# A change to a kernel

A Trainium2 kernel in raw Bass. Each change is traced through the code before it is run; then its result is given, and at the end why.

## The inputs

From the reference program:

~~~python
D_MODEL = 1024
BATCH = 1
SEQ = 256
DEPTH = 1
CONV_C = 1024
CONV_W = 31
FOX_HEADS = 16
FOX_HD = 64
FOX_W = FOX_HEADS * FOX_HD
Q_BLOCK = 128
IN_SPLITS = (CONV_C, CONV_C, FOX_W, FOX_W, FOX_W, FOX_HEADS, D_MODEL, D_MODEL)
IN_COLS = sum(IN_SPLITS)
PEER_HEADS = 8
PEER_NKEYS = 128
PEER_EXPERTS = PEER_NKEYS * PEER_NKEYS
PEER_DK = 256
PEER_TOPK = 16
PEER_CHUNK = 128
EPS = 1e-6
NEG = -1e30
MEM_LEN = 256
MIX_WIDTH = 768
N_BRANCHES = 3
RNN_BLOCKS = 8
RNN_BLOCK = MIX_WIDTH // RNN_BLOCKS
RNN_CONV = 4
LRU_C = 8.0
GLA_HEADS = 4
GLA_DK = MIX_WIDTH // 2 // GLA_HEADS
GLA_DV = MIX_WIDTH // GLA_HEADS
GLA_LOW_RANK = 16
GLA_NORMALIZER = 16.0
GLA_CHUNK = 64
MEM_HEADS = 4
MEM_HEAD_DIM = MIX_WIDTH // MEM_HEADS
D_FF = 3 * D_MODEL
FFN_CONV = 3
IN_SPLITS_2 = (MIX_WIDTH, GLA_HEADS * GLA_DK, GLA_HEADS * GLA_DK, GLA_HEADS * GLA_DV,
             GLA_HEADS * GLA_DV, GLA_LOW_RANK, MEM_HEADS * MEM_HEAD_DIM, N_BRANCHES * D_MODEL)
N_IN = sum(IN_SPLITS_2)
def setup_inputs(seed=0):
    out = dict(first_inputs(seed))
    for name, value in second_inputs(seed + 1).items():
        if name != "x":
            out[name + "_2"] = value
    return out
def setup_inputs(seed=0):
    import zlib
    import numpy as np
    out = dict(_drawn_inputs(seed))
    spreads = {}
    factors = {'norm_mix_2': 3.541,
     'rnn_conv_b_2': 23.264,
     'rg_b_a_2': 200.0,
     'rg_b_x_2': 64.0,
     'gla_b_decay_2': 21.751,
     'gla_norm_2': 8.0,
     'mem_norm_2': 8.0,
     'norm_ffn_2': 12.233,
     'ffn_conv_b_2': 24.776,
     'final_norm_2': 23.399}
    for name, (base, spread) in spreads.items():
        noise = np.random.default_rng([zlib.crc32(name.encode()), seed]).standard_normal(out[name].shape)
        drawn = base * np.exp(spread * noise) if base else spread * noise
        out[name] = __import__('jax').numpy.asarray(drawn.astype(out[name].dtype))
    for name, factor in factors.items():
        out[name] = (out[name] * factor).astype(out[name].dtype)
    return out
~~~

## The kernel

This version passes the check below. Parts that the changes do not touch are left out, as marked.

~~~python
from contextlib import ExitStack
import math
import numpy as np
import concourse.bass as bass
from concourse import mybir
F32 = mybir.dt.float32
F32R = mybir.dt.float32r
BF16 = mybir.dt.bfloat16
F16 = mybir.dt.float16
U32 = mybir.dt.uint32
ALU = mybir.AluOpType
ACT = mybir.ActivationFunctionType
AX = mybir.AxisListType
P = 128
# ... lines 15 to 20 left out
TILE = 1024
RAW = 2
BANKS = 4
# ... lines 24 to 42 left out
GCHUNK = 64
# ... lines 44 to 69 left out
class Chunk:
    def __init__(self, index, raw, bank, split):
        self.index = index
        self.raw = raw
        self.bank = bank
        self.split = split
# ... lines 76 to 79 left out
def plan_chunks():
    plan, order = {}, []
    landings, holder, bank_uses = {}, {}, [0] * BANKS
    banked_so_far, splits, tenant = 0, 0, 0
    def section(name, count, banked=True, split=True, tiles=(0, 1), transfers=1):
        nonlocal banked_so_far, splits, tenant
        plan[name] = []
        for _ in range(count):
            c = Chunk(len(order), len(order) % RAW, banked_so_far % BANKS, splits if split else None)
            for v in tiles:
                at = (c.raw, v)
# ... lines 91 to 98 left out
            if split:
                splits += 1
                tenant = c.index + 1
            order.append(c)
            plan[name].append(c)
    for j in range(4):
        section(f"conv_in{j}", 2)
    section("f", 1, split=False, tiles=(1,))
    for name in ("q", "k", "v", "ga", "gb"):
        section(name, 4)
    for name in ("conv_out", "fox_out", "mix_out"):
        section(name, 4)
    section("peer_q", 8)
    section("keys", 1, banked=False, split=False)
    section("u", P // 2)
    section("ev", P // 2, banked=False)
    section("mem_k", 3)
    section("mem_v", 3)
    section("z_rnn", 3)
    section("dec", 1, split=False, tiles=(1,))
    for name, count in (("zqk", 3), ("zv", 3), ("zmq", 3), ("gate0", 4), ("zg", 3), ("branch0", 4),
                        ("gate2", 4), ("branch2", 4), ("gate1", 4), ("branch1", 4), ("out2", 4)):
        section(name, count, transfers=3 if name.startswith("branch") else 1)
    section("up", KF)
    section("down", 3 * 4, banked=False)
    return plan, order
def build(nc, t):
    plan, order = plan_chunks()
    ctx = ExitStack()
    with ctx:
        def sb(name, shape, dt=F32):
            return ctx.enter_context(nc.sbuf_tensor(name, shape, dt))
        def sem(name):
            return ctx.enter_context(nc.semaphore(name))
        gemm = [ctx.enter_context(nc.psum_tensor(f"gemm{i}", [P, 512], F32)) for i in range(BANKS)]
        aux = [ctx.enter_context(nc.psum_tensor(f"aux{i}", [P, 512], F32)) for i in range(4)]
# ... lines 135 to 142 stand in the diff
        sb("ahead_of_h", [P, 8])
        h_hi = sb("h_hi", [P, KD, T], F32R)
        with nc.sbuf_tensor("mem_sq", [P, KD, T], F32) as mem_sq:
            pass
        h_lo = sb("h_lo", [P, KD, T], F32R)
        sb("behind_h", [P, 8])
        std = sb("std", [P, T])
        rstd = sb("rstd", [P, T])
        params = sb("params", [P, NPAR])
        ones = sb("ones", [P, P])
        ident = sb("ident", [P, P])
        zeros = sb("zeros", [P, P], BF16)
        iota = sb("iota", [P, P])
        keep = sb("keep", [P, T])
        epsc = sb("epsc", [P, 1])
        root = sb("root", [P, 1])
        with nc.sbuf_tensor("small", [P, 15 * T], F32) as small:
            pass
        mem_lo = sb("mem_lo", [P, KD, T], F32R)
        sb("small_rest", [P, 7 * T])
        with nc.sbuf_tensor("big", [P, P * T], F32) as big:
            pass
        y_hi = sb("y_hi", [P, KD, T], F32R)
        y_lo = sb("y_lo", [P, KD, T], F32R)
        m_lo = sb("m_lo", [P, KD, T], F32R)
        f_hi = sb("f_hi", [P, KF, T], F32R)
        f_lo = sb("f_lo", [P, KF, T], F32R)
        x_hi = sb("x_hi", [P, KD, T], F32R)
        x_lo = sb("x_lo", [P, KD, T], F32R)
        AT_M, AT_X, AFTER_X = (n * KD * T for n in (2, 9, 11))
# ... lines 173 to 238 left out
        a_hi, a_lo = [act_parts[:, i:i + 4, :].rearrange("p (c v) t -> p c v t", c=2) for i in (0, 4)]
# ... lines 240 to 279 left out
        third = [slice(n * KD, (n + 1) * KD) for n in range(3)]
# ... lines 281 to 299 left out
        hi_ready = [sem(f"hi_ready{v}") for v in range(2)]
        lo_ready = [sem(f"lo_ready{v}") for v in range(2)]
# ... lines 302 to 305 left out
        (params_in, consts, gained, ffn_scaled, squared, paired, sumsq, stdev, rstd_done, normed, h_ready, h_rounded, h_split,
# ... lines 307 to 310 left out
         ob_ready, mix_ready) = [sem(n) for n in (
# ... lines 312 to 316 left out
             "ob_ready mix_ready").split()]
        (keys_scored, keys_moved, topk_done, gate_exp, gates_ready, routed_psum, routed,
         mem_rounded, mem_split, a_rounded, a_split, x2_done, experts_done, experts_turned) = [sem(n) for n in (
             "keys_scored keys_moved topk_done gate_exp gates_ready routed_psum routed "
             "mem_rounded mem_split a_rounded a_split x2_done experts_done experts_turned").split()]
# ... lines 322 to 326 left out
        (mem_in, rg_in, wdec_in, pads2, rnn_conv, rg_psum, rg_moved, lam_abs, lam_exp, lam_ln, lam_ready,
         la_ready, a_ready, tanh_ready, w_ready, root_ready, ig_used, rnn_done,
         dec_psum, gla_y, gla_abs, gla_soft, gla_sum, gla_exp, gla_qk, kend_psum, kend_moved,
         gla_scored, gla_scores_moved, gla_masked, states_psum, states_done, o_psum, o_squared,
         o_sumsq, o_std, out_b_done, sg_sig, gate0_on,
         outa_rounded, outa_split, outb_rounded, outb_split, outc_rounded, outc_split,
         m_rounded, m_split, a_folded,
         ms_psum, ms_max, ms_exp, ms_probs, mpT_psum, mpT_moved, mo_psum, mo_moved, merge_done,
         ffn_first, ffn_conv, ffn_gelu, ffn_act, ffn_rounded, ffn_split, x4_done, stored) = [sem(n) for n in (
             "mem_in rg_in wdec_in pads2 rnn_conv rg_psum rg_moved lam_abs lam_exp lam_ln lam_ready "
             "la_ready a_ready tanh_ready w_ready root_ready ig_used rnn_done "
             "dec_psum gla_y gla_abs gla_soft gla_sum gla_exp gla_qk kend_psum kend_moved "
             "gla_scored gla_scores_moved gla_masked states_psum states_done o_psum o_squared "
             "o_sumsq o_std out_b_done sg_sig gate0_on "
             "outa_rounded outa_split outb_rounded outb_split outc_rounded outc_split "
             "m_rounded m_split a_folded "
             "ms_psum ms_max ms_exp ms_probs mpT_psum mpT_moved mo_psum mo_moved merge_done "
             "ffn_first ffn_conv ffn_gelu ffn_act ffn_rounded ffn_split x4_done stored").split()]
        N_CONSTS = 15
        Y_STEPS = (4, 6)
        beside_heads = [(name, i, v) for name in ("gb", "conv_out") for i in range(4) for v in range(2)]
        MQ_TILES = (0, 1, 2, 4, 5, 6)
        def par(name, col=0, rows=P, n=1):
            c = PCOL[name] + col
            return params[0:rows, c:c + n]
        def by_k(tile, m, rows=P, n=KD):
            return tile[0:rows, 0:n * m].rearrange("p (k m) -> p k m", m=m)
        def taken(eng, c, it=0):
            eng.wait_ge(tile_done[1], it * BANKS + (c.index + 1))
# ... lines 356 to 361 stand in the diff
                    eng.wait_ge(hi_ready[v], c.split + 1)
                    if c.tenant:
                        eng.wait_ge(tile_done[v], c.tenant)
                else:
                    eng.wait_ge(hi_ready[v], it * BANKS + (c.split + 1))
                    eng.wait_ge(tile_done[v], it * BANKS + c.index)
                if c.index in packed:
                    hi, lo = by_k(w_hi[v], P), by_k(w_lo[v], P)
                    eng.tensor_tensor(lo[:, :, 0:C96], by_k(raw[c.raw][v], C96), hi[:, :, 0:C96], ALU.subtract)
# ... lines 371 to 377 stand in the diff
        packed = {c.index: (s, 2 * i) for s, name in enumerate(PACKED) for i, c in enumerate(plan[name])}
        def packed_source(name, n):
            if name == "zqk":
                name, n = ("zq", n) if n < GH else ("zk", n - GH)
            return t[f"w_{name}"][n]
        def spare_columns(n):
            return spare[:, n // 3, :, n % 3 * SPILL:(n % 3 + 1) * SPILL]
        floats = {c.index: TILE for c in order}
        FOLD = P - C96
        folded = {c.index for name in ("branch0", "branch1", "branch2") for c in plan[name]}
        floats.update({n: KB * P for n in folded})
        def fold(tile, j):
            return tile[C96:P, j:KB:KB // 2, :], slice(j * FOLD, (j + 1) * FOLD)
        ITS = P // (2 * BANKS)
        HALF = P // 4
        OPEN_PEER, OPEN_UP = 1, 4
        g_parts = (f_hi[:, 2 * KD:3 * KD, :], f_lo[:, 0:KD, :])
        MEM_NORM = 2 * HALF - 3 * BANKS
        ROUTED = 5
        NORM_WAIT = 16
        block = ctx.enter_context(nc.Block())
        @block.sync
        def _(sp):
            for n in range(4):
                part = slice(2 * n, 2 * n + 2)
                sp.dma_start(xres[:, part, :], t["xT"].rearrange("(k p) t -> p k t", p=P)[:, part, :]).then_inc(x_in[n], 16)
            sp.dma_start(params[:, :], t["params"]).then_inc(params_in, 16)
            def load(c, v, src):
                last = c.last[v]
                if last is not None and last.split is not None:
                    sp.wait_ge(lo_ready[v], last.split + 1)
                elif last is not None:
                    sp.wait_ge(tile_done[v], last.index + 1)
                rows, n = src.shape
                if c.index in folded:
                    tile = raw[c.raw][v]
                    sp.dma_start(tile[0:C96, 0:KB * P], src[:, 0:KB * P]).then_inc(landed[c.raw][v], 16)
                    for b in range(2):
# ... lines 416 to 418 left out
                        sp.dma_start(dst, src_b).then_inc(landed[c.raw][v], 16)
                    return
                sp.dma_start(raw[c.raw][v][0:rows, 0:n], src).then_inc(landed[c.raw][v], 16)
            def load_packed(name, c, v, n):
                s = PACKED.index(name)
                if n % 3 == 0:
                    if s:
                        last = plan[PACKED[s - 1]][(n + 2) // 2]
                        sp.wait_ge(lo_ready[n % 2], last.split + 1)
# ... lines 428 to 430 left out
            def looped(name):
# ... lines 432 to 434 left out
                with sp.Fori(1, len(plan[name]) // BANKS) as it:
                    for s in range(BANKS):
                        c = plan[name][s]
                        for v in range(2):
                            sp.wait_ge(lo_ready[v], it * BANKS + (c.split - RAW + 1))
                            src = t[f"w_{name}"][bass.ds(it * 2 * BANKS + (2 * s + v), 1), :, :]
                            sp.dma_start(raw[c.raw][v][:, :], src.rearrange("i p n -> p (i n)")
                                         ).then_inc(landed[c.raw][v], 16)
            for name, chunks in plan.items():
                if name in ("u", "ev", "up"):
                    looped(name)
                    continue
                for i, c in enumerate(chunks):
                    for n, v in enumerate(c.landing):
# ... lines 449 to 457 left out
            for n in range(4):
                part = slice(2 * n, 2 * n + 2)
# ... lines 460 to 463 left out
        def _(pool):
# ... lines 465 to 484 left out
            def sections(first, last):
                for c in order[plan[first][0].index:plan[last][-1].index + 1]:
                    if c.split is not None:
                        subtract(pool, c, n=floats[c.index])
            def planes(first, its, tiles):
                with pool.Fori(0, its) as it:
                    for c in order[first.index:first.index + BANKS]:
                        subtract(pool, c, it, tiles)
            sections("conv_in0", "peer_q")
            planes(plan["u"][0], ITS // 2, (0, 1))
            for b in range(2):
                pool.wait_ge(planes_used[b], HALF + 1)
            pool.dma_start(memT, t["memT"].rearrange("(k p) t -> p k t", p=P)).then_inc(mem_in, 16)
            planes(plan["ev"][HALF], ITS // 2, (1,))
# ... lines 499 to 506 left out
            for v in range(2):
                pool.wait_ge(lo_ready[v], plan["zg"][1].split + 1)
# ... lines 509 to 522 left out
        def _(pe):
            def product(c, m, it=None, x=(h_hi, h_lo), steps=KD):
                for v in range(2):
                    product_tile(c, v, m, it, x, steps)
            def bank_free(c, it=None):
                if it is not None:
# ... lines 529 to 531 left out
            def product_tile(c, v, m, it=None, x=(h_hi, h_lo), steps=KD):
                if v == 0:
                    bank_free(c, it)
                chunks = 0 if it is None else it * BANKS
                out = pair(gemm[c.bank], m)[:, v, :]
                pe.wait_ge(hi_ready[v], chunks + (c.split + 1))
                w = by_k(w_hi[v], m, n=steps)
                for n, act_part in enumerate(x):
                    for k in range(steps):
                        mm = pe.matmul(out, w[:, k, :], act_part[:, k, :], start=(n == k == 0), stop=False)
                mm.then_inc(hi_used[v], 1)
                pe.wait_ge(lo_ready[v], chunks + (c.split + 1))
                w = by_k(w_lo[v], m, n=steps)
                for k in range(steps):
                    mm = pe.matmul(out, w[:, k, :], x[0][:, k, :], start=False, stop=(k == steps - 1))
                mm.then_inc(tile_done[v], 1)
            def paced_product(c, m, rounded, split, before, x=(h_hi, h_lo), step=2):
                bank_free(c)
                both = pair(gemm[c.bank], m)
                hi, lo = [by_k(w, m) for w in w_hi], by_k(w_lo[0], m)
                for v in range(2):
                    pe.wait_ge(hi_ready[v], c.split + 1)
                for k in range(KD):
                    if k % step == 0:
                        pe.wait_ge(rounded, before + k // step + 1)
                    for v in range(2):
                        pe.matmul(both[:, v, :], hi[v][:, k, :], x[0][:, k, :], start=(v == k == 0), stop=False,
                                  skip_group_check=True)
                    if k == 0:
                        pe.wait_ge(lo_ready[0], c.split + 1)
                    mm = pe.matmul(both[:, 0, :], lo[:, k, :], x[0][:, k, :], start=False, stop=False,
                                   skip_group_check=True)
                mm.then_inc(tile_done[0], 1)
                for v in range(2):
                    for k in range(KD):
                        if v == 0 and k % step == 0:
                            pe.wait_ge(split, before + k // step + 1)
                        mm = pe.matmul(both[:, v, :], hi[v][:, k, :], x[1][:, k, :], start=False,
                                       stop=(v == 0 and k == KD - 1), skip_group_check=True)
                    mm.then_inc(hi_used[v], 1)
                pe.wait_ge(lo_ready[1], c.split + 1)
                lo = by_k(w_lo[1], m)
                for k in range(KD):
                    mm = pe.matmul(both[:, 1, :], lo[:, k, :], x[0][:, k, :], start=False, stop=(k == KD - 1),
# ... lines 576 to 581 left out
            def narrow(c, m, src):
                pe.wait_ge(landed[c.raw][1], 16 * c.landing[1])
                pe.wait_ge(evacuated[c.bank], c.bank_use - 1)
                w = by_k(raw[c.raw][1], m)
# ... lines 586 to 591 left out
            def by_token(c, x=(h_hi, h_lo)):
# ... lines 593 to 601 left out
                for v in range(2):
                    pe.wait_ge(hi_ready[v], c.split + 1)
                    w = by_k(w_hi[v], CW, n=KD // 2)
                    part(x[0], w, v, begins=(v == 0))
                    part(x[1], w, v).then_inc(hi_used[v], 1)
                    pe.wait_ge(lo_ready[v], c.split + 1)
                    part(x[0], by_k(w_lo[v], CW, n=KD // 2), v, ends=(v == 1)).then_inc(tile_done[v], 1)
# ... lines 609 to 624 left out
            paced_product(order[0], P, h_rounded, h_split, 0)
            for c in order[1:plan["f"][0].index]:
# ... lines 627 to 639 left out
            def scores(h):
# ... lines 641 to 643 left out
                for qb, cols in enumerate((slice(0, P), slice(P, CAUSAL))):
                    pe.matmul(bank[:, cols], q[:, h // 2, qb * P:(qb + 1) * P], kT[:, h // 2, 0:(qb + 1) * P],
                              start=(qb == 0), stop=False, skip_group_check=True)
                for qb, cols in enumerate((slice(0, P), slice(P, CAUSAL))):
# ... lines 648 to 657 left out
            def values(h):
# ... lines 659 to 664 left out
                both = slice(h // 2 * P, (h // 2 + 1) * P)
# ... lines 666 to 701 left out
            for v in range(2):
                pe.wait_ge(landed[kc.raw][v], 16 * kc.landing[v])
            for g in range(TT * 4):
# ... lines 705 to 709 left out
                for i in range(4):
                    v, at = divmod(h0 + i, HALVES // 2)
                    mm = pe.matmul(aux[g % 4][:, i * NK:(i + 1) * NK], qp[:, h0 + i, tt * P:(tt + 1) * P],
                                   raw[kc.raw][v][:, at * NK:(at + 1) * NK], start=True, stop=True)
# ... lines 714 to 720 left out
                        product(c, P, it)
            pe.wait_ge(h_rounded, 12)
            pe.wait_ge(h_split, 12)
            expert_scores(0, ROUTED + 1)
            pe.wait_ge(gates_ready, 1)
            for n, src in enumerate((e1, e2, sc)):
                for tt in range(TT):
                    mm = pe.transpose(aux[n][:, tt * P:(tt + 1) * P],
                                      src[:, tt].rearrange("p h k -> p (h k)"), ident[:, :])
                mm.then_inc(routed_psum, 1)
            expert_scores(ROUTED + 1, ITS // 2)
            def gate_planes(half, s, it):
                b = s % 2
                pe.wait_ge(hots_ready[b], it * 2 + (half * HALF // 2 + s // 2 + 1))
                pe.wait_ge(planes_used[b], it * 2 + (half * HALF // 2 + s // 2 + 1))
                for n in range(GROUP):
                    for part in range(GATE_PARTS):
                        mm = pe.matmul(aux[b][:, n * P // 2:(n + 1) * P // 2], hot2[:, b, n // 2, :, n % 2],
                                       hot1[:, b, part, n // 2, :, n % 2], start=(part == 0), stop=(part == GATE_PARTS - 1))
                mm.then_inc(planes_ready[b], 1)
            with pe.Fori(0, ITS // 2) as it:
                for s in range(BANKS):
                    gate_planes(0, s, it)
                    product(plan["u"][HALF + s], P, it)
            moved(pe, plan["u"])
            for b in range(4):
                pe.matmul(gemm[b][:, :], zeros[:, :],
                          zeros[:, :].unsqueeze(1).to_broadcast([P, 4, P]), start=True, stop=False,
                          skip_group_check=True)
# ... lines 750 to 758 stand in the diff
                                mm = pe.matmul(gemm[2 * half + tt][:, :], a[:, c.raw, v, tt * P:(tt + 1) * P],
                                               w[v][:, half * (D // 2):(half + 1) * (D // 2)],
                                               start=False, stop=False, skip_group_check=True)
                        if a is a_lo:
                            mm.then_inc(hi_used[v], 1)
                    mm.then_inc(tile_done[v], 1)
            with pe.Fori(0, ITS // 2) as it:
                for s in range(BANKS):
                    gate_planes(1, s, it)
                    expert_values(plan["ev"][s], it)
            for first, last in ((HALF, MEM_NORM), (MEM_NORM, 2 * HALF)):
                with pe.Fori(0, (last - first) // BANKS) as it:
                    for c in plan["ev"][first:first + BANKS]:
                        expert_values(c, it)
                if first == HALF:
                    sum_gathered(2, mem_sq)
            for b in range(4):
                pe.matmul(gemm[b][:, :], zeros[:, :],
                          zeros[:, :].unsqueeze(1).to_broadcast([P, 4, P]), start=False, stop=True,
                          skip_group_check=True).then_inc(experts_done, 1)
            def turn_experts(half):
                for tt in range(TT):
                    pe.wait_ge(experts_moved[tt], half + 1)
                for d in range(half * KD // 2, (half + 1) * KD // 2):
                    for tt in range(TT):
                        mm = pe.transpose(aux[d // 2][:, (d % 2) * T + tt * P:(d % 2) * T + (tt + 1) * P],
                                          experts[:, tt, d * P:(d + 1) * P], ident[:, :])
                    if d % 2:
                        mm.then_inc(experts_turned, 1)
            pe.wait_ge(mem_split, 2)
            for i, c in enumerate(plan["mem_k"]):
# ... lines 790 to 797 left out
            for i, c in enumerate(plan["mem_v"]):
# ... lines 799 to 876 left out
            for h in range(GH):
                for n in range(NCH):
                    lo, cols = (n % 2) * GCHUNK, slice(n * GCHUNK, (n + 1) * GCHUNK)
                    at_col = (h * TT + n // 2) * GCHUNK
                    mm = pe.matmul(aux[2][lo:lo + GCHUNK, at_col:at_col + GCHUNK], emg[:, h, cols],
                                   eg[:, h, cols], start=True, stop=True)
            mm.then_inc(gla_scored, 1)
            def gla_states(n):
                lo = (n % 2) * GCHUNK
                for half in range(2):
# ... lines 887 to 892 left out
                    for i in range(2):
                        h = 2 * half + i
                        mm = pe.matmul(bank[0:GDK, i * GDV:(i + 1) * GDV],
                                       kendT[lo:lo + GCHUNK, n // 2, h, :],
                                       vg[lo:lo + GCHUNK, n // 2, h * GDV:(h + 1) * GDV],
# ... lines 898 to 909 left out
            def gla_out(h0):
                if h0:
                    pe.wait_ge(o_std, h0)
                def out(h, parity, vh, half):
                    bank = aux[2 * (h % 2) + parity][0:C96, 0:T].rearrange("p (v n i) -> p v n i", v=2, n=TT)
                    return bank[:, vh, half, :], slice(h * GDV + vh * C96, h * GDV + (vh + 1) * C96)
                for h in (h0, h0 + 1):
                    for vh in range(2):
                        for half in range(TT):
                            for parity in range(2):
                                lo = parity * GCHUNK
                                dst, vcols = out(h, parity, vh, half)
                                mm = pe.matmul(dst, vg[lo:lo + GCHUNK, half, vcols], sT[lo:lo + GCHUNK, h, half, :],
# ... lines 923 to 940 left out
            for h0 in range(0, GH, 2):
                for i in range(2):
# ... lines 943 to 948 left out
                    product(plan["branch0"][h0 + i], P, x=a_parts, steps=KB)
# ... lines 950 to 952 left out
            for c in plan["branch2"]:
                product(c, P, x=c_parts, steps=KB)
# ... lines 955 to 957 left out
            for c in plan["branch1"]:
                product(c, P, x=b_parts, steps=KB)
# ... lines 960 to 969 left out
            for i, c in enumerate(plan["down"]):
# ... lines 971 to 974 left out
                for v in range(2):
                    for w, x, ready in ((w_hi, f_hi, hi_ready), (w_hi, f_lo, hi_ready), (w_lo, f_hi, lo_ready)):
                        pe.wait_ge(ready[v], c.split + 1)
                        for k in range(KD):
                            mm = pe.matmul(pair(aux[pr])[:, v, :], w[v][:, k * P:(k + 1) * P], x[:, g * KD + k, :],
                                           start=(g == v == k == 0 and w is w_hi and x is f_hi),
                                           stop=(g == 2 and w is w_lo and k == KD - 1), skip_group_check=True)
                        if x is f_lo:
# ... lines 983 to 993 left out
        def _(act):
            def squares(src, dst=sq, ready=None):
                act.activation(root[:, :], epsc[:, :], ACT.Sqrt)
                for n in range(4):
                    part = slice(2 * n, 2 * n + 2)
# ... lines 999 to 1007 left out
            def round_h(j, beside=None):
                for q in range(4):
                    part = slice(2 * q, 2 * q + 2)
# ... lines 1011 to 1013 left out
                    act.activation(h_hi[:, part, :], sq[:, part, :], ACT.Copy).then_inc(h_rounded, 1)
            def gained_pairs(name, opening, gain, dst, dst_sq):
                for n in range(4):
                    look_ahead(plan[name][n].index + 1)
                    moved(act, plan[name][n:n + 1])
                    for k in (2 * n, 2 * n + 1):
                        ins = act.activation(dst[:, k, :], xres[:, k, :], ACT.Identity, scale=par(gain, k))
                    ins.then_inc(h_rounded, 1)
                    if n == 3:
                        act.wait_ge(h_split, 4 * opening + 1)
                    for k in (2 * n, 2 * n + 1):
                        ins = act.activation(pair(aux[n % 3])[:, k % 2, :], xres[:, k, :], ACT.Identity,
                                             scale=par(gain, k))
                    ins.then_inc(gained, 1)
                    part = slice(2 * n, 2 * n + 2)
                    act.activation(dst_sq[:, part, :], xres[:, part, :], ACT.Square).then_inc(squared, 1)
                act.activation(root[:, :], epsc[:, :], ACT.Sqrt)
            def round_parts(dst, src, signal, parts=2, tiles=KD):
                n = tiles // parts
                for i in range(parts):
                    act.activation(dst[:, n * i:n * i + n, :], src[:, n * i:n * i + n, :], ACT.Copy).then_inc(signal, 1)
            def round_weights(c, it=0):
                for v in range(2):
                    round_tile(c, v, it)
            def round_tile(c, v, it=0):
                act.wait_ge(landed[c.raw][v], it * (16 * BANKS // RAW) + 16 * c.landing[v])
                if c.split:
                    act.wait_ge(hi_used[v], it * BANKS + c.split)
                    act.wait_ge(lo_ready[v], it * BANKS + c.split)
                if c.index in packed:
                    s, n = packed[c.index]
                    hi = by_k(w_hi[v], P)
                    act.activation(hi[:, :, 0:C96], by_k(raw[c.raw][v], C96), ACT.Copy)
                    act.wait_ge(spare_in[(n + v) // 3], 16 * (s + 1))
# ... lines 1048 to 1054 stand in the diff
                for n in range(ahead[0], end):
                    c, v = order[n // 2], n % 2
                    if c.split is not None:
                        round_tile(c, v)
                ahead[0] = max(ahead[0], end)
            def evacuate(c, out, src, func=ACT.Copy, **kw):
                look_ahead(c.index + 1)
                taken(act, c)
                act.activation(out, src, func, **kw).then_inc(evacuated[c.bank], 1)
            def evacuate_packed(c, dst, spilled):
                n, bank = packed[c.index][1], pair(gemm[c.bank])
                look_ahead(c.index + 1)
                taken(act, c)
                act.activation(dst, bank[0:C96], ACT.Copy)
                for v in range(2):
                    block, j = divmod(n + v, 3)
                    ins = act.activation(spilled[j * SPILL:(j + 1) * SPILL, block], bank[C96:P, v, :], ACT.Copy)
                ins.then_inc(evacuated[c.bank], 1)
            act.wait_ge(consts, 1)
            squares(xres, ready=lambda n: act.wait_ge(x_in[n], 16))
            deviation(0)
            look_ahead(0)
            round_h(0)
            for j in range(4):
                gc, vc = plan[f"conv_in{j}"]
                evacuate(gc, sig[:, 2 * j:2 * j + 2, :], pair(gemm[gc.bank]), ACT.Sigmoid)
                evacuate(vc, zc[:, 2 * j:2 * j + 2, PADC:], pair(gemm[vc.bank]))
            fchunk = plan["f"][0]
            act.wait_ge(params_in, 16)
            evacuate(fchunk, fy, gemm[fchunk.bank][0:HEADS, 0:T], ACT.Identity, bias=par("fox_bf", rows=HEADS))
            for i, c in enumerate(plan["q"]):
# ... lines 1086 to 1088 left out
                act.activation(q_even[0:HD, 2 * i:2 * i + 2, :], pair(gemm[c.bank])[0:HD], ACT.Copy)
                act.activation(q_odd[HD:P, 2 * i:2 * i + 2, :], pair(gemm[c.bank])[HD:P],
                               ACT.Copy).then_inc(evacuated[c.bank], 1)
                if i < CPARTS:
                    rows = slice(i * APART, i * APART + HEADS)
                    act.activation(sel[rows], ident[rows, rows].unsqueeze(2).to_broadcast([HEADS, HEADS, P]),
                                   ACT.Copy).then_inc(sel_ready, 1)
            def conv_to_sbuf(j):
                act.wait_ge(conv_summed, j + 1)
                act.activation(zv[:, 2 * j:2 * j + 2, :], pair(aux[j]), ACT.Copy).then_inc(conv_moved, 1)
            for i, c in enumerate(plan["k"]):
# ... lines 1100 to 1109 left out
            for i, c in enumerate(plan["v"]):
# ... lines 1111 to 1117 left out
            def gate_raw(i, func=ACT.Copy):
# ... lines 1119 to 1123 left out
            for half in range(2):
                part = slice(4 * half, 4 * half + 4)
# ... lines 1126 to 1137 left out
            def exponent(h):
                act.wait_ge(negmax_ready, h + 1)
                for qb, cols in enumerate((slice(0, P), slice(P, CAUSAL))):
# ... lines 1141 to 1144 left out
            def copy_turned(h):
# ... lines 1146 to 1148 left out
                act.activation(pT_sb[:, h % 2, :], aux[2][:, 0:CAUSAL], ACT.Copy).then_inc(pT_ready, 1)
# ... lines 1150 to 1159 left out
            for j in range(HEADS + 3):
                pair_done = (j - 3) // 2 if j >= 3 and j % 2 else None
                if pair_done is not None:
                    act.wait_ge(pv_done, 2 * pair_done + 2)
                    act.activation(ob[0:HD, pair_done, :], aux[3][0:HD, 0:T], ACT.Copy)
                    act.activation(ob[HD:P, pair_done, :], aux[3][HD:P, T:2 * T], ACT.Copy).then_inc(ob_ready, 1)
# ... lines 1166 to 1169 left out
                if j in Y_STEPS:
                    part = slice(4 * Y_STEPS.index(j), 4 * Y_STEPS.index(j) + 4)
                    act.wait_ge(conv_act, 1)
                    act.activation(y_hi[:, part, :], zv[:, part, :], ACT.Copy).then_inc(y_rounded, 1)
# ... lines 1174 to 1178 left out
                if pair_done is not None:
# ... lines 1180 to 1182 left out
                    act.activation(x_hi[:, pair_done, :], ob[:, pair_done, :], ACT.Copy).then_inc(ob_rounded, 1)
            act.activation(gb, gb, ACT.Sigmoid).then_inc(gates_on, 1)
            act.wait_ge(tile_done[1], plan["conv_out"][-1].index + 1)
            for i in range(4):
                part = slice(2 * i, 2 * i + 2)
                look_ahead(plan["fox_out"][i].index + 1)
                act.wait_ge(mix_ready, i + 1)
                act.activation(y_hi[:, part, :], ga[:, part, :], ACT.Copy).then_inc(y_rounded, 1)
# ... lines 1191 to 1195 left out
            for g in range(TT * 4):
                tt, h0 = divmod(4 * g, HALVES)
                act.wait_ge(keys_scored, g + 1)
                act.activation(ks[:, tt, h0:h0 + 4, :], aux[g % 4][:, :].rearrange("p (h n) -> p h n", h=4),
                               ACT.Copy).then_inc(keys_moved, 1)
            def gelu(c, plane, it):
                taken(act, c, it)
                act.activation(act_peer[:, plane, :], pair(gemm[c.bank]),
                               ACT.Gelu_apprx_tanh).then_inc(evacuated[c.bank], 1)
            def gelus(first, last):
                with act.Fori(first, last) as it:
                    for s, c in enumerate(plan["u"][:BANKS]):
                        round_weights(order[c.index + 1], it)
                        gelu(c, bass.ds(it * 2 * BANKS + 2 * s, 2), it)
            def round_acts(c, plane, it=0):
                act.wait_ge(tile_done[1], it * BANKS + (c.index - 1))
                act.activation(a_hi[:, c.raw, :, :], act_peer[:, plane, :], ACT.Copy).then_inc(a_rounded, 1)
            def value_steps(first, its):
                with act.Fori(0, its) as it:
                    for s in range(first, first + BANKS):
                        c = plan["ev"][s + 1]
                        round_acts(c, bass.ds(it * 2 * BANKS + 2 * (s + 1), 2), it)
                        round_weights(c, it)
            def value_ahead(s):
                c = plan["ev"][s + 1]
                round_acts(c, slice(2 * (s + 1), 2 * (s + 1) + 2))
                round_weights(c)
            def last_value_steps(first):
                for s in range(first, min(first + BANKS, P // 2 - 1)):
                    if s + 1 == HALF:
                        for b in range(2):
                            act.wait_ge(planes_used[b], HALF + 1)
                    value_ahead(s)
            gelus(0, ROUTED)
            act.wait_ge(topk_done, 1)
            act.activation(sc, sc, ACT.Exp).then_inc(gate_exp, 1)
            gelus(ROUTED, ITS // 2)
            act.wait_ge(routed, 1)
            gelus(ITS // 2, ITS)
            for b in range(2):
                act.wait_ge(planes_used[b], HALF // 2 + 1)
            act.wait_ge(tile_done[1], plan["u"][-1].index + 1)
            round_acts(plan["ev"][0], slice(0, 2))
            value_steps(0, ITS // 2 - 1)
            last_value_steps(HALF - BANKS)
            value_steps(HALF, (MEM_NORM - HALF) // BANKS - 1)
            act.wait_ge(mem_in, 16)
            squares(memT, mem_sq, ready=lambda n: value_ahead(MEM_NORM - BANKS + n - 1) if n else None)
            value_ahead(MEM_NORM - 1)
            value_steps(MEM_NORM, (2 * HALF - MEM_NORM) // BANKS - 1)
            deviation(2)
            last_value_steps(2 * HALF - BANKS)
            ahead[0] = 2 * (plan["ev"][-1].index + 1)
            act.wait_ge(normed, 1)
            round_parts(h_lo, memT, mem_rounded)
            look_ahead(plan["mem_k"][0].index)
            for half in range(2):
                act.wait_ge(experts_done, 2 * half + 2)
                act.activation(experts[:, 1, half * (D // 2):(half + 1) * (D // 2)], gemm[2 * half + 1][:, :],
                               ACT.Copy).then_inc(experts_moved[1], 1)
            mem_k, mem_v = plan["mem_k"], plan["mem_v"]
            look_ahead(mem_k[1].index, 1)
            def squares_psum(ready):
                act.activation(root[:, :], epsc[:, :], ACT.Sqrt)
                for n in range(4):
                    ready(n)
                    act.activation(sq[:, 2 * n, :], xres[:, 2 * n, :], ACT.Square)
                    act.activation(aux[n][:, 0:T], xres[:, 2 * n + 1, :], ACT.Square).then_inc(squared, 1)
            squares_psum(lambda n: act.wait_ge(x2_done, n + 1))
            for i in range(2):
                evacuate_packed(mem_k[i], mk[:, 2 * i:2 * i + 2, :], mk[:, 6:8])
# ... lines 1267 to 1274 left out
            act.activation(mv[:, :, 0:CW], pair(gemm[mem_v[0].bank]), ACT.Copy).then_inc(evacuated[mem_v[0].bank], 1)
# ... lines 1276 to 1285 left out
            for i, c in enumerate(plan["z_rnn"]):
# ... lines 1287 to 1302 left out
            for i, c in enumerate(plan["zv"]):
# ... lines 1304 to 1318 left out
            def mem_copy(u):
# ... lines 1320 to 1323 left out
                act.activation(mpT[:, :, qb * P:(qb + 1) * P],
                               aux[2][:, 0:MEM].rearrange("p (m q) -> p m q", m=TT), ACT.Copy).then_inc(mpT_moved, 1)
# ... lines 1326 to 1342 left out
            for u in range(MH * QB + 2):
                if u < MH * QB:
                    mem_exp(u)
                if u >= 3 and u % 2:
# ... lines 1347 to 1349 left out
                    if h < MH - 1:
                        act.activation(out_c[:, 2 * h:2 * h + 2, :], pair(aux[3], C96), ACT.Copy).then_inc(mo_moved, 1)
                    else:
                        for j in range(KB // 2):
                            dst, rows = fold(all_c, j)
                            ins = act.activation(dst, pair(aux[3])[rows], ACT.Copy)
# ... lines 1356 to 1368 left out
            for tt in range(TT):
                act.wait_ge(kend_psum, tt + 1)
                act.activation(kendT[:, tt].rearrange("p h d -> p (h d)"), aux[tt][:, 0:GH * GDK],
                               ACT.Copy).then_inc(kend_moved, 1)
            act.wait_ge(gla_scored, 1)
            act.activation(sT, aux[2][:, :].rearrange("p (h n i) -> p h n i", h=GH, n=TT),
                           ACT.Copy).then_inc(gla_scores_moved, 1)
            act.wait_ge(ig_used, 1)
            for i, c in enumerate(plan["zg"]):
# ... lines 1378 to 1380 left out
                if i == 1:
                    act.wait_ge(rnn_done, 1)
                    for j in range(KB // 2):
                        dst, rows = fold(all_a, j)
                        act.activation(dst, out_a[rows, KB:K96, :], ACT.Copy).then_inc(a_folded, 1)
# ... lines 1386 to 1402 left out
            for h0 in range(0, GH, 2):
                for h in (h0, h0 + 1):
                    for parity in range(2):
                        bank = aux[2 * (h % 2) + parity][0:C96, 0:T].rearrange("p (v n i) -> p v n i", v=2, n=TT)
                        act.wait_ge(o_psum, 2 * h + parity + 1)
                        act.activation(by_parity(out_b, h, parity), bank, ACT.Copy)
# ... lines 1409 to 1424 left out
            for i in range(4):
                look_ahead(plan["branch1"][i].index + 1)
                act.wait_ge(merge_done, 4 + i + 1)
                part = slice(2 * i, 2 * i + 2)
                act.activation(x_hi[:, part, :], merged[:, part, :], ACT.Copy).then_inc(m_rounded, 1)
# ... lines 1430 to 1444 left out
            def ffn_round(b, n):
                act.wait_ge(ffn_act, n + 1)
                plane = slice(n, n + 1) if isinstance(n, int) else bass.ds(n, 1)
                act.activation(f_hi[:, plane, :].rearrange("p a t -> p (a t)"), ffp[b],
                               ACT.Copy).then_inc(ffn_rounded, 1)
            def up_step(s, n, it=0, first=False):
                c = plan["up"][s]
                round_tile(order[c.index + 1], 0, it)
                if not first:
                    ffn_gelus((s + 1) % 2, n - 1)
                round_tile(order[c.index + 1], 1, it)
# ... lines 1456 to 1476 left out
        def _(dve):
# ... lines 1478 to 1513 left out
            def normalise_split(i, j, gain, inverse=rstd[:, :]):
# ... lines 1515 to 1517 left out
                def rest(q):
                    part = slice(2 * q, 2 * q + 2)
# ... lines 1520 to 1532 left out
            def rest_parts(dst, src, part_hi, rounded, split, parts=2, tiles=KD):
                n = tiles // parts
                for i in range(parts):
                    part = slice(n * i, n * i + n)
                    dve.wait_ge(rounded, i + 1)
                    dve.tensor_tensor(dst[:, part, :], src[:, part, :], part_hi[:, part, :],
                                      ALU.subtract).then_inc(split, 1)
            def open_residual(name, norm, opening, parts, src):
                for n, c in enumerate(plan[name]):
                    taken(dve, c)
                    part = slice(2 * n, 2 * n + 2)
# ... lines 1544 to 1604 left out
            def move_scores(h):
# ... lines 1606 to 1611 left out
                for qb, cols in enumerate((slice(0, P), slice(P, CAUSAL))):
# ... lines 1613 to 1615 left out
            def divide(h):
# ... lines 1617 to 1619 left out
                for qb, cols in enumerate((slice(0, P), slice(P, CAUSAL))):
# ... lines 1621 to 1643 left out
            for j in range(HEADS + 3):
# ... lines 1645 to 1650 left out
                if j in Y_STEPS:
                    half = Y_STEPS.index(j)
                    part = slice(4 * half, 4 * half + 4)
# ... lines 1654 to 1669 left out
            def mix_rest(i):
                part = slice(2 * i, 2 * i + 2)
                dve.wait_ge(y_rounded, 2 + i + 1)
                dve.tensor_tensor(y_lo[:, part, :], ga[:, part, :], y_hi[:, part, :], ALU.subtract).then_inc(y_split, 1)
            for i, c in enumerate(plan["fox_out"]):
# ... lines 1675 to 1685 left out
            def norm2_rest(q):
                part = slice(2 * q, 2 * q + 2)
# ... lines 1688 to 1690 left out
            for i, c in enumerate(plan["peer_q"]):
# ... lines 1692 to 1701 left out
            def best(outs, src):
                for v, i, s in outs:
                    step(dve.max(v[:, 0:8], s))
                for n, (v, i, s) in enumerate(outs):
# ... lines 1706 to 1766 left out
            for n, (dst, done) in enumerate(((e1T, planes_used[0]), (e2T, planes_used[1]), (gT, routed))):
                dve.wait_ge(routed_psum, n + 1)
                if dst is gT:
# ... lines 1770 to 1781 left out
            def hots(half, s, it):
# ... lines 1783 to 1792 left out
                dve.wait_ge(hot_ready, it * BANKS + (half * HALF + s + 1))
# ... lines 1794 to 1796 left out
            def apply_gates(half, s, it):
                b = s % 2
                dve.wait_ge(planes_ready[b], it * 2 + (half * HALF // 2 + s // 2 + 1))
# ... lines 1800 to 1803 left out
            def subtract_acts(c, plane, it):
                dve.wait_ge(a_rounded, it * BANKS + (c.index - plan["ev"][0].index + 1))
                dve.tensor_tensor(a_lo[:, c.raw, :, :], act_peer[:, plane, :], a_hi[:, c.raw, :, :],
                                  ALU.subtract).then_inc(a_split, 1)
            def value_step(s, it, gates):
                c = plan["ev"][s]
                if gates:
                    hots(1, s, it)
                subtract_acts(c, bass.ds(it * 2 * BANKS + 2 * s, 2) if gates is not None
                              else slice(2 * s, 2 * s + 2), it)
# ... lines 1814 to 1821 left out
            with dve.Fori(0, ITS // 2) as it:
                for s in range(BANKS):
                    hots(0, s, it)
                    subtract(dve, plan["u"][HALF + s], it, (0, 1))
                    moved(dve, plan["u"][HALF - 1:HALF])
                    apply_gates(0, s, it)
            value_steps(0, ITS // 2, True)
            value_steps(HALF, (MEM_NORM - HALF) // BANKS - 1, False)
# ... lines 1830 to 1832 left out
            value_steps(MEM_NORM, (2 * HALF - MEM_NORM) // BANKS - 1, False)
            normalise(2, memT, memT, "mem_norm_2",
                      beside=lambda n: value_step(2 * HALF - BANKS + n, 0, None))
# ... lines 1836 to 1988 left out
            def merged_rest(i):
                part = slice(2 * i, 2 * i + 2)
# ... lines 1991 to 2055 left out
            def ffn_subtract(b, n):
                dve.wait_ge(ffn_rounded, n + 1)
                plane = slice(n, n + 1) if isinstance(n, int) else bass.ds(n, 1)
# ... lines 2059 to 2095 left out
def _weights(a):
# ... lines 2097 to 2110 left out
    w["keys"] = keys.transpose(0, 3, 1, 2).reshape(2, P, TILE)
    w["u"] = a["peer_u"].reshape(P, P, KD, P).transpose(0, 3, 2, 1).reshape(P, P, TILE)
    w["ev"] = a["peer_v"].reshape(P, P, TILE)
# ... lines 2114 to 2124 left out
    w["up"] = np.stack([_columns(part(a["w_up_2"][0], v * DFF, DFF), P) for v in range(2)], axis=1).reshape(2 * KF, P, TILE)
    w["down"] = np.stack([_columns(g, P) for g in a["w_down_2"][0].reshape(3, D, D)]).reshape(
        3, 4, 2, P, TILE).transpose(1, 0, 2, 3, 4).reshape(-1, P, TILE)
# ... lines 2128 to 2152 left out
~~~

## The check

Each version is built for the chip and then run in the instruction-level simulator with its race detector on. The run must end, and the outputs must be finite and agree with the reference within bounds. A version can fail by a data race, a semaphore race, a deadlock, NaN or inf, wrong values, a read of memory that it has not written, or a refusal by the build. The simulator fills memory that was never written with NaN and refuses most reads of bytes that still belong to an earlier tile. The race detector takes semaphore waits and drains, with what follows from them, as order. Queue order serves between TensorE's matmuls and transposes, except in the row-tile case below; on another engine it does not order a compute instruction's write after an earlier compute instruction's read, whatever the distance. It also counts as data races, when nothing orders them, two engines on one PSUM bank and 32-partition quadrant, reads included; two matmuls from different row tiles of one tiling mode into one bank and quadrant; and two Pool instructions in which different Q7 cores both read or both write the same 16 partitions, the cores being counted from each operand's start partition. A wait on an engine's compute instruction covers its earlier compute instructions. Most reads of SBUF or PSUM bytes last written under another tensor's name are refused, padding included.

## Change 1, to the kernel above

~~~diff
--- before.py
+++ after.py
@@ -135,8 +135,10 @@
         def pair(bank, rows=P):
             return bank[0:rows, :].rearrange("p (n t) -> p n t", n=2)
         raw = [[sb(f"raw{r}{v}", [P, TILE]) for v in range(2)] for r in range(RAW)]
-        w_hi = [sb(f"w_hi{v}", [P, TILE], F32R) for v in range(2)]
-        w_lo = [sb(f"w_lo{v}", [P, TILE], F32R) for v in range(2)]
+        wide_hi = [sb(f"w_hi{v}", [P, TILE + 16], F32R) for v in range(2)]
+        wide_lo = [sb(f"w_lo{v}", [P, TILE + 16], F32R) for v in range(2)]
+        w_hi, w_lo = [[w[:, 0:TILE] for w in wide] for wide in (wide_hi, wide_lo)]
+        ev_hi, ev_lo = [[w[:, 8:8 + TILE] for w in wide] for wide in (wide_hi, wide_lo)]
         xres = sb("xres", [P, KD, T])
         with nc.sbuf_tensor("act_parts", [P, KD, T], F32R) as act_parts:
             pass
@@ -356,6 +358,9 @@
         def moved(eng, chunks):
             for b in sorted({c.bank for c in chunks}):
                 eng.wait_ge(evacuated[b], max(c.bank_use for c in chunks if c.bank == b))
+        expert_rows = {c.index for c in plan["ev"]}
+        def parts_of(c, v):
+            return (ev_hi[v], ev_lo[v]) if c.index in expert_rows else (w_hi[v], w_lo[v])
         def subtract(eng, c, it=None, tiles=(0, 1), n=TILE):
             for v in tiles:
                 if it is None:
@@ -371,7 +376,8 @@
                     eng.tensor_tensor(lo[:, :, C96:P], spare_columns(packed[c.index][1] + v), hi[:, :, C96:P],
                                       ALU.subtract).then_inc(lo_ready[v], 1)
                     continue
-                eng.tensor_tensor(w_lo[v][:, 0:n], raw[c.raw][v][:, 0:n], w_hi[v][:, 0:n],
+                hi, lo = parts_of(c, v)
+                eng.tensor_tensor(lo[:, 0:n], raw[c.raw][v][:, 0:n], hi[:, 0:n],
                                   ALU.subtract).then_inc(lo_ready[v], 1)
         PACKED = ("mem_k", "z_rnn", "zqk", "zmq", "zg")
         SPILL = P - C96
@@ -750,9 +756,9 @@
             def expert_values(c, it):
                 for v in range(2):
                     pe.wait_ge(hi_ready[v], it * BANKS + (c.split + 1))
-                    steps = ((w_hi, a_hi, a_rounded), (w_hi, a_lo, a_split), (w_lo, a_hi, lo_ready[v]))
+                    steps = ((ev_hi, a_hi, a_rounded), (ev_hi, a_lo, a_split), (ev_lo, a_hi, lo_ready[v]))
                     for w, a, ready in steps:
-                        n = c.split + 1 if w is w_lo else c.index - plan["ev"][0].index + 1
+                        n = c.split + 1 if w is ev_lo else c.index - plan["ev"][0].index + 1
                         pe.wait_ge(ready, it * BANKS + n)
                         for tt in range(TT):
                             for half in range(2):
@@ -1048,7 +1054,7 @@
                     act.activation(hi[:, :, C96:P], spare_columns(n + v), ACT.Copy).then_inc(hi_ready[v], 1)
                     return
                 n = floats[c.index]
-                act.activation(w_hi[v][:, 0:n], raw[c.raw][v][:, 0:n], ACT.Copy).then_inc(hi_ready[v], 1)
+                act.activation(parts_of(c, v)[0][:, 0:n], raw[c.raw][v][:, 0:n], ACT.Copy).then_inc(hi_ready[v], 1)
             ahead = [0]
             def look_ahead(upto, tiles=2):
                 end = min(2 * upto + tiles, 2 * len(order))
~~~

### Trace

1. The diff, hunk by hunk.
   - Hunk 1: the four weight tensors `w_hi0/1` and `w_lo0/1` grow from 1024 to 1040 F32R columns. `w_hi, w_lo` become slices of columns 0..1023, and `ev_hi, ev_lo` slices of columns 8..1031 of the same tensors.
   - Hunk 2: a set `expert_rows` of the indices of `plan["ev"]`, and `parts_of(c, v)`, which picks the window by `c.index`.
   - Hunk 3: the general arm of `subtract` reads and writes through `parts_of`; the semaphore `lo_ready[v]` is unchanged.
   - Hunk 4: PE's `expert_values` reads `ev_hi` and `ev_lo`, with the identity test moved to `ev_lo`.
   - Hunk 5: the general arm of `round_tile` on ScalarE writes `parts_of(c, v)[0]`; `hi_ready[v]` is unchanged.

2. Space and operands. Each tensor grows by 16 × 4 = 64 bytes per partition, 256 bytes in all; the full total cannot be formed from the printed lines and the growth is small. The window begins 8 × 4 = 32 bytes in. The Trainium skill's SBUF page asks that an operand start at a multiple of its element size, and 32 is a multiple of 4. Column 8 + 1024 = 1032 is below 1040, so nothing runs past the row. The partitions still come from dim 0. Legal.

3. Do slices serve where tensors stood? `by_k` does `tile[0:rows, 0:n * m].rearrange(...)`, and the down product does `w[v][:, k * P:(k + 1) * P]`; both are plain slicing of an access pattern. In the down product `w is w_hi` compares the list objects, and `w_hi` is still one list. In `expert_values`, `w is ev_lo` picks `c.split + 1` for the third step and the count of activations for the first two, as before. These close.

4. Which chunk object names each chunk in the loops? `parts_of` judges by the index of the template object at build time, but a `Fori` body serves many chunks with one template. Each loop has to be checked for a trip that leaves the section of its template.

5. Constants: `ITS = P // (2 * BANKS)` = 128 / 8 = 16; `HALF` = 32; `section("u", P // 2)` has 64 chunks, and `section("ev", P // 2, banked=False)` follows at once. If u[0].index is U, then ev[0].index is U + 64.

6. Pool and DVE on u: `planes(plan["u"][0], ITS // 2, (0, 1))` runs 8 trips of 4, u[0]..u[31]. DVE's loop uses `plan["u"][HALF + s]` for 8 trips, u[32]..u[63]. Neither leaves u. PE's `product(plan["u"][HALF + s], P, it)` ends at 32 + 3 + 7·4 = 63. These use the window at column 0 consistently.

7. ScalarE's rounding during u: `for s, c in enumerate(plan["u"][:BANKS]): round_weights(order[c.index + 1], it)`. The templates are u[1], u[2], u[3], u[4].
   - Trip 0: they round u[1]..u[4].
   - Trip 7: 28 + 1 .. 28 + 4, that is u[29]..u[32].
   - Trip 15, the last of `gelus(ITS // 2, ITS)`: 61, 62, 63 and 64. Chunk 64 after u[0] is ev[0].
   So the last body of the last trip rounds ev[0] with template u[4].

8. Which window does that write take? `parts_of(u[4], v)` tests `c.index in expert_rows`; U + 4 is not there, so it gives `w_hi[v]`. The operand is fixed at build time and does not depend on `it`. The rounded ev[0] thus goes to columns 0..1023 of `wide_hi[v]`.

9. Is ev[0] perhaps rounded again? The ev rounding lines are `c = plan["ev"][s + 1]` in `value_steps(0, ITS // 2 - 1)`, beginning at s = 0 with ev[1], and the same form in `value_ahead`. `round_acts(plan["ev"][0], slice(0, 2))` rounds the activations only. `ahead[0] = 2 * (plan["ev"][-1].index + 1)` skips the section afterwards. No printed line rounds ev[0] a second time. The count agrees: `hi_ready[v]` reaches ev[0].split + 1 through the u-loop increment, and that is the value which PE waits for.

10. What is read? `expert_values(plan["ev"][0], it)` at it = 0 waits `hi_ready[v]` ≥ ev[0].split + 1, met by the write in step 8, and reads `ev_hi[v][:, half * 512 ...]`. Half 0 covers tensor columns 8..519, half 1 columns 520..1031. Columns 8..1023 hold ev[0] shifted by eight places; columns 1024..1031 are asked for as well.

11. Does anything write columns 1024..1031 beforehand? Every `w_hi` use is confined to 0..1023. The first rounding through `ev_hi` is ev[1], and `round_tile` holds it with `act.wait_ge(hi_used[v], it * BANKS + c.split)` and `lo_ready[v]` at the same count. With ev[1].split = ev[0].split + 1, this needs ev[0]'s `mm.then_inc(hi_used[v], 1)`, which follows PE's reads, and ev[0]'s subtraction. The eight columns are therefore unwritten on every schedule when ev[0] is used. The tensors are allocated under their own names at the start of `build`, so no earlier scratch tensor supplies those bytes.

12. The subtraction of ev[0] meets the same gap. `value_step` takes `c = plan["ev"][s]`; its later lines are left out, so which engine subtracts ev[0] is not shown. Any call with an ev template, after hunk 3, reads `hi[:, 0:n]` with n = 1024 from column 8, including 1024..1031. Even without counting on it, PE's read in step 10 stands on printed lines alone.

13. The other boundaries. Pool's `planes(plan["ev"][HALF], ITS // 2, (1,))` covers ev[32]..ev[63] with ev templates. `value_steps(HALF, 6)`, from (56 − 4 − 32)/4... the sum needs redoing: `MEM_NORM` = 64 − 12 = 52, so (52 − 32)/4 − 1 = 4 trips, rounding ev[33]..ev[48], all inside ev. `value_steps(MEM_NORM, 2)` rounds ev[53]..ev[60]. `last_value_steps` stops at `P // 2 - 1`, so its last rounding is ev[63]. From mem_k on, `look_ahead` uses the true chunk objects. The "up" loop rounds `order[c.index + 1]` and may reach down, but both take column 0. Only the crossing from u to ev is broken.

14. Order between windows: the windows overlap in bytes, but PE signals `hi_used` and `tile_done` after its reads and the existing waits gate the next rounding and subtraction. No new race shows, and no wait or increment was altered, so no deadlock or semaphore race arises.

15. Weighing. The certain fault is that ev[0] is rounded through the template u[4] at column 0 while its readers begin at column 8. Those reads take eight columns that nobody wrote, which the simulator holds as NaN. The shift by eight would give wrong values as well, but the unwritten read is met at the first use of ev[0], before any output. The forecast is a read of memory never written; its NaN spreading into the expert sums is the nearest alternative description.

Verdict before the run: it reads memory that it has not written, or goes out of bounds (chance of passing: 3 in 100).

### Result

The version read memory that it had not written, or went out of bounds.

~~~text
RuntimeError: Attempt to read data for sbuf tensor w_hi0 (id: 10) accessed memory that's partially uninitialized
~~~

## Trying a fix

Steps 7 to 11 found it: `w_hi0` is the tensor under `ev_hi[0]`. Template u[4] rounds ev[0] into columns 0..1023, so columns 1024..1031 of the shifted read are unwritten. Rounding ev[0] needs its true chunk, hence an unrolled last trip; step 13's other boundaries need no mending.

~~~diff
--- before.py
+++ after.py
@@ -1238,5 +1238,8 @@
             gelus(ROUTED, ITS // 2)
             act.wait_ge(routed, 1)
-            gelus(ITS // 2, ITS)
+            gelus(ITS // 2, ITS - 1)
+            for n, c in enumerate(plan["u"][-BANKS:], len(plan["u"]) - BANKS):
+                round_weights(order[c.index + 1])
+                gelu(c, slice(2 * n, 2 * n + 2), 0)
             for b in range(2):
                 act.wait_ge(planes_used[b], HALF // 2 + 1)
~~~

The last four bodies take u[60]..u[63], so `order[c.index + 1]` ends at the real ev[0], and `parts_of` gives columns 8..1031. With `it` 0, the true `split`, `landing` and `index` supply the 15 trips' offsets; banks, raw buffers, planes 120..127 and increments stay as they were. The risk left is in unprinted lines: the counting of `landing`, and the subtraction of ev[0], which likely goes through `subtract` with an ev template. Chance of passing: 90 in 100.

The patched version passed the check.

The patched version passed, so the unrolled trip and whatever left-out lines subtract ev[0] agree with the shifted windows in the simulator; the patched version was not run on a chip. It cures the fault, adds no wait and gives up only one loop trip, which is now written out. An explicit window passed to `round_weights` inside the loop would not do in its place: the body of `gelus(ITS // 2, ITS)` is built once, and the call that rounds ev[0] in the last trip rounds u[36], u[40] and so on up to u[60] in the trips before. The forecast's "likely" about `subtract` is a guess at left-out lines.

## Why change 1 failed

The deciding rule comes from the message and the check: the bytes that a matmul or a subtraction reads must be written before they are read. Before the change one window served both sections, so the choice of template could not change the window.

By the code, ev[0]'s high part is read eight columns off, with eight columns of unknown content. A subtraction of ev[0] with an ev template would form the low part as `raw` minus that same shifted part, so for finite content most of the error would cancel in the sum; how wrong a chip's result would be is not shown.

The trace in hindsight. One claim is unsupported: step 15 says that the shift by eight would give wrong values as well. With an ev template, which step 12 allows, `subtract` writes `raw` minus the shifted `ev_hi` to `ev_lo`, and the sum of the two parts restores the weights up to the rounding of a low part that is no longer small; what remains, for finite content, is that rounding and an error in the small `a_lo` product. Steps 7 and 8 decided the outcome, and steps 10 and 11 added the eight unwritten columns. Step 13's first count of 6 was corrected in the same step to (52 − 32) / 4 − 1 = 4.

Step 12 named the left-out lines behind ev[0]'s subtraction and did not rest on them. The message names no reader: it may be that subtraction or PE's second half, columns 520..1031, since the first half, 8..519, is fully written. The failing run stopped without showing the effect of the shift on the values. Step 14's claim of no new race was not reached by the failing run; the run of the patched version reports none with the same windows.

To carry over. When a buffer window is chosen in Python from a chunk's index, check every `Fori` body whose template stands for later chunks, above all a look-ahead by one whose last trip crosses into the next section.
